# A change to a kernel

A Trainium2 kernel in raw Bass. Each change is traced through the code before it is run; then its result is given, and at the end why.

## The inputs

From the reference program:

~~~python
D_MODEL = 1024
BATCH = 1
SEQ = 256
DEPTH = 2
N_MIXERS = 4
F32 = jnp.float32
ROPE_THETA = 10000.0
DEEPNORM_ALPHA = (2.0 * DEPTH) ** 0.25
DEEPNORM_BETA = (8.0 * DEPTH) ** -0.25
LN_EPS = 1e-5
NEG_INF = -1e30
D_FF = ((8 * D_MODEL + 3 * 256 - 1) // (3 * 256)) * 256
RWKV_HEAD_DIM = 64
RWKV_HEADS = D_MODEL // RWKV_HEAD_DIM
RWKV_LORA_DECAY = 64
RWKV_LORA_ICLR = 64
RWKV_LORA_GATE = 128
RWKV_GN_EPS = 64e-5
GDN_HEAD_DIM = 128
GDN_HEADS = D_MODEL // GDN_HEAD_DIM
GDN_CONV = 4
GDN_CHUNK = 64
GDN_QKV = 3 * GDN_HEADS * GDN_HEAD_DIM
GDN_PROJ = 4 * GDN_HEADS * GDN_HEAD_DIM + 2 * GDN_HEADS
DIFF_HEADS = 8
DIFF_HEAD_DIM = D_MODEL // (2 * DIFF_HEADS)
ATTN_Q_BLOCK = 128
SWA_HEAD_DIM = 64
SWA_Q_HEADS = D_MODEL // SWA_HEAD_DIM
SWA_KV_HEADS = SWA_Q_HEADS // 8
SWA_WINDOW = 128
SWA_QKV = (SWA_Q_HEADS + 2 * SWA_KV_HEADS) * SWA_HEAD_DIM
N_META = 16
BLOCK = 128
SSD_HEADS = 8
SSD_HEAD_DIM = 64
SSD_D = SSD_HEADS * SSD_HEAD_DIM
SSD_GROUPS = 2
SSD_STATE = 64
def setup_inputs(seed=0):
    out = dict(first_inputs(seed))
    for name, value in second_inputs(seed + 1).items():
        if name != "x":
            out[name + "_2"] = value
    return out
def setup_inputs(seed=0):
    import zlib
    import numpy as np
    out = dict(_drawn_inputs(seed))
    spreads = {}
    factors = {'rwkv_w1': 8.0,
     'rwkv_w2': 8.0,
     'rwkv_a0': 5.752,
     'rwkv_k_k': 4.178,
     'rwkv_gn_g': 8.0,
     'rwkv_gn_b': 8.0,
     'gdn_norm_g': 8.0,
     'conv_b_2': 6.205,
     'd_skip_2': 8.0,
     'ssd_norm_g_2': 7.804,
     'fox_f_b_2': 27.984,
     'mla_q_norm_g_2': 8.0,
     'mla_kv_norm_g_2': 8.0}
    for name, (base, spread) in spreads.items():
        noise = np.random.default_rng([zlib.crc32(name.encode()), seed]).standard_normal(out[name].shape)
        drawn = base * np.exp(spread * noise) if base else spread * noise
        out[name] = jnp.asarray(drawn.astype(out[name].dtype))
    for name, factor in factors.items():
        out[name] = (out[name] * factor).astype(out[name].dtype)
    return out
~~~

## The kernel

This version passes the check below. Parts that the changes do not touch are left out, as marked.

~~~python
from contextlib import ExitStack
import numpy as np
import concourse.bass as bass
from concourse import mybir
ALU = mybir.AluOpType
ACT = mybir.ActivationFunctionType
F32 = mybir.dt.float32
F32R = mybir.dt.float32r
AX_X = mybir.AxisListType.X
P = 128
D = 1024
DT = D // P
SEQ = 256
# ... lines 14 to 20 left out
RING = 5
HIGHS = 3
# ... lines 23 to 25 left out
DECAY_SCALE = float(np.exp(-0.5))
# ... lines 27 to 32 stand in the diff
def _dense(name, layer, n_tiles, k_tiles):
# ... lines 34 to 93 left out
def param_columns():
    cols, at = {}, 0
    def add(name, n):
        nonlocal at
        cols[name] = at
        at += n
# ... lines 100 to 125 left out
def constants():
    parts, cols, at = [], {}, 0
    def add(name, a):
        nonlocal at
        a = np.asarray(a, np.float32)
        full = np.zeros((P, a.shape[1]), np.float32)
        full[: a.shape[0]] = a
        cols[name] = at
        at += a.shape[1]
        parts.append(full)
    i = np.arange(P)
# ... lines 137 to 145 stand in the diff
    lv = [(r // 2 ** (l + 1) == c // 2 ** (l + 1)) & (r // 2**l % 2 == 1) & (c // 2**l % 2 == 0) for l in range(7)]
    add("level0T", lv[0].T)
    for l in range(1, 7):
# ... lines 149 to 155 stand in the diff
    add("hsel8", np.concatenate([np.repeat(np.arange(8)[None, :] == j, P, 0) for j in range(8)], 1))
    add("reset64", np.broadcast_to((np.arange(SEQ) % 64 != 0)[None, :], (P, SEQ)))
    add("half", np.stack([i < 64, i >= 64], 1))
# ... lines 159 to 169 stand in the diff
        self.sent, self.taken, self.last = {}, {}, None
    def sig(self, sem):
        self.sent[sem] = self.sent.get(sem, 0) + 1
        self.last = (sem, self.sent[sem])
        return sem
    def nth(self, sem, n=1):
        self.taken[sem] = self.taken.get(sem, 0) + n
        return self.taken[sem]
def first_and_second_block(nc, stream, ada, params, consts, xin, cin, meta, out):
# ... lines 179 to 182 left out
    CC, _ = constants()
    nv, na, ng = nc.vector, nc.scalar, nc.gpsimd
    with ExitStack() as ctx:
        def sb(name, shape):
            return ctx.enter_context(nc.sbuf_tensor(name, shape, F32))
        def sem(name):
            return ctx.enter_context(nc.semaphore(name))
# ... lines 190 to 200 left out
        arena = over("arena", [P, SLOTS, DT, TALL], F32, arena_at)
# ... lines 202 to 206 left out
        con = sb("con", [P, CC["_n"]])
# ... lines 208 to 213 left out
        small = sb("small", [P, 3, TALL])
        silu_t = sb("silu_t", [P, 2, TALL])
        XX = sb("XX", [P, 4, 2, P])
        ZZ = sb("ZZ", [P, 4, P])
        TOK = sb("TOK", [P, 2, 3, P])
        AZ = sb("AZ", [P, 2, 2, P])
        PP = sb("PP", [P, 4, P])
# ... lines 221 to 226 stand in the diff
        slab_used = sem("slab_used")
        inputs_loaded, cond_loaded, consts_loaded = sem("inputs_loaded"), sem("cond_loaded"), sem("consts_loaded")
        ada_loaded = [sem(f"ada_loaded{n}") for n in range(HIGHS)]
        ada_used, first_piece, later_piece = sem("ada_used"), sem("first_piece"), sem("later_piece")
        piece_summed, ada_scaled = sem("piece_summed"), sem("ada_scaled")
# ... lines 232 to 237 left out
        vstep, astep, pool_step = sem("vector_step"), sem("scalar_step"), sem("pool_step")
        full = {r: [sem(f"bank{b}_full_for_{r}") for b in range(BANKS)] for r in ("vector", "scalar")}
        full_for_vector, full_for_scalar = full["vector"], full["scalar"]
        free = {r: [sem(f"bank{b}_free_by_{r}") for b in range(BANKS)] for r in ("vector", "scalar")}
# ... lines 242 to 246 left out
        square_added, base_ready, sums_ready = sem("square_added"), sem("residual_base_ready"), sem("base_sums_ready")
        shift_ready, shift_squared = sem("shift_ready"), sem("shift_squared")
        var_ready, std_ready = sem("var_ready"), sem("std_ready")
        normed, input_high_ready = sem("normed"), sem("input_high_ready")
        lerp_ready, lerp_used = sem("lerp_ready"), sem("lerp_used")
# ... lines 252 to 257 stand in the diff
        def square_sums(T):
# ... lines 259 to 261 left out
        def tl(i, j, T=SEQ, t0=0):
            return arena[:, i, j, t0:t0 + T]
        def pc(name, j=0, rows=P, width=1):
            return par[0:rows, PC[name] + j:PC[name] + j + width]
        def cm(name, w=P, off=0, rows=P, r0=0):
            return con[r0:rows, CC[name] + off:CC[name] + off + w]
        ident = cm("ident")
# ... lines 269 to 277 left out
        flat = lambda s, a, b: arena[:, s].rearrange("p j t -> p (j t)")[:, a:b]
# ... lines 279 to 284 left out
        MV = flat(3, 4 * TALL, 4 * TALL + 768).rearrange("p (n f) -> p n f", n=3)
        CB = flat(9, 0, 864).rearrange("p (g f) -> p g f", g=2)
        PKT = XX[:, :, :, :].rearrange("p a b f -> p (a b f)")[:, 0:864].rearrange("p (n f) -> p n f", n=2)
        def prob(h):
            return arena[:, 2, 4:7] if h % 2 else prob_even
# ... lines 290 to 295 stand in the diff
        block = ctx.enter_context(nc.Block())
        @block.sync
        def _(sp):
# ... lines 299 to 307 left out
            sp.dma_start(cond[:, :], cin).then_inc(cond_loaded, 16)
            for a in range(HIGHS):
                ada_slab(a)
            for dst, src in ((par[:, :], params), (arena[:, XAS, :, META:TALL], xin), (arena[:, US, :, 0:META], meta)):
                sp.dma_start(dst, src).then_inc(inputs_loaded, 16)
# ... lines 313 to 327 stand in the diff
                js = slice(4 * half, 4 * half + 4)
                sp.wait_ge(output_ready, 4 * half + 4)
                sp.dma_start(out[:, js], arena[:, US, js, META:TALL]).then_inc(stored, 16)
            sp.wait_ge(stored, 32)
        @block.tensor
        def _(eng):
            pe = Counts()
            prev = [None] * BANKS
            at, owed, given_back = [0], [], [0]
            def freed(b):
                r = prev[b] or "vector"
                n = pe.nth(free[r][b], 1 if prev[b] else 0)
                prev[b] = None
                return free[r][b], n
            def mm(o, l, r, start=True, stop_=True, hold=False):
                ins = nc.tensor.matmul(o, l, r, start=start, stop=stop_, skip_group_check=True)
                if owed and not hold:
                    ins.then_inc(owed.pop(0), 1)
                return ins
            def transpose_to(o, x, rows=P, hold=False):
                ins = nc.tensor.transpose(o, x, con[0:rows, CC["ident"]:CC["ident"] + rows])
                if owed and not hold:
                    ins.then_inc(owed.pop(0), 1)
                return ins
            def closing(b, reader):
                prev[b] = reader
                return full[reader][b]
            def told(b, reader):
                return full[reader][b]
# ... lines 357 to 517 left out
            def inverse(levels):
# ... lines 519 to 537 left out
            def sum_piece(n, b, ready):
                eng.wait_ge(ready, pe.nth(ready))
                eng.wait_ge(*freed(b))
                for f in range(DT):
                    m = mm(bank[b][:, f:f + 1], acc[:, n % 2, P * f:P * f + P], one[:, :], True, True, hold=f == 7)
                    if f == 7:
                        m.then_inc(piece_summed, 1)
                prev[b] = "vector"
# ... lines 546 to 549 left out
            B4 = [0, 1, 2, 3]
# ... lines 551 to 569 left out
            for n in range(8):
# ... lines 571 to 573 left out
                mm(bank[b][:, 0:SEQ], wk[0:64, :], small[0:64, 0, 0:SEQ], True, True, hold=True).then_inc(closing(b, "scalar"), 1)
                eng.wait_ge(*freed(b + 1))
# ... lines 576 to 581 stand in the diff
            eng.wait_ge(a2p, pe.nth(a2p))
            project("g2", 0, 8, 1, lambda k: small[:, 1, 0:SEQ], SEQ, B4, "scalar", final=True)
            left(PROJ_SLABS)
            eng.wait_ge(consts_loaded, 16)
# ... lines 586 to 588 left out
# ... lines 589 to 692 stand in the diff
            spread(small[0:16, 0, 0:SEQ], "hselT", 16, B4, told)
# ... lines 694 to 696 left out
            spread(small[0:16, 2, 0:SEQ], "hselT", 16, B4)
# ... lines 698 to 703 stand in the diff
            norm(SEQ)
            first_four("gdn", [("gdn_in", 0, n) for n in range(4)], SEQ, [told(b, "vector") for b in B4])
            prev[0:4] = ["scalar"] * 4
# ... lines 707 to 975 left out
        def _(eng):
# ... lines 977 to 1001 left out
            def scaled(a_slab):
                at = a_slab % HIGHS
                eng.wait_ge(ada_loaded[at], 16 * (a_slab // HIGHS + 1))
                for half in range(2):
                    k = 2 * (a_slab % PIECE_SLABS) + half
                    piece = a_slab // PIECE_SLABS
                    to = ada_ring[:, at, half] if k else acc[:, piece % 2]
                    if k == 0:
                        eng.wait_ge(piece_summed, piece - 1)
                    act(to, ada_ring[:, at, half], ACT.Copy, scale=cond[:, k:k + 1]).then_inc(a.sig(ada_scaled), 1)
# ... lines 1012 to 1039 left out
            def copies(n_tiles, banks, dst, func=ACT.Copy, T=SEQ, last=None, **kw):
                for n in range(n_tiles):
                    b = banks[n % len(banks)]
                    eng.wait_ge(full_for_scalar[b], a.nth(full_for_scalar[b]))
                    act(dst(n), bank[b][:, 0:T], func, **{k: v(n) for k, v in kw.items()}).then_inc(a.sig(last if last and n == n_tiles - 1 else free["scalar"][b]), 1)
# ... lines 1045 to 1047 left out
            B4 = [0, 1, 2, 3]
# ... lines 1049 to 1053 left out
            for n in range(8):
                for half, dst in ((0, 5), (1, 6)):
                    b = 2 * (n % 2) + half
                    eng.wait_ge(full_for_scalar[b], a.nth(full_for_scalar[b]))
                    act(tl(dst, n), bank[b][:, 0:SEQ], ACT.Sigmoid, bias=pc("a0" if half else "w0", n)).then_inc(a.sig(free["scalar"][b]), 1)
            for n in range(8):
                b = B4[n % 4]
# ... lines 1061 to 1067 stand in the diff
            eng.wait_ge(consts_loaded, 16)
            eng.wait_ge(v2a, a.nth(v2a))
            act(slot(9)[:, :, 0:SEQ], slot(2)[:, :, 0:SEQ], ACT.Square).then_inc(a.sig(a2p), 1)
# ... lines 1071 to 1101 stand in the diff
            act(slot(3)[:, :, 0:SEQ], slot(5)[:, :, 0:SEQ], ACT.Square).then_inc(a.sig(a2p), 1)
            eng.wait_ge(v2a, a.nth(v2a))
            act(small[0:16, 2, 0:SEQ], small[0:16, 2, 0:SEQ], ACT.Sqrt).then_inc(a.sig(a2v), 1)
            eng.wait_ge(ada_used, ADA_SLABS)
# ... lines 1106 to 1261 left out
        def _(eng):
            v = Counts()
            def over_tiles(ap, n, T):
                return ap.unsqueeze(1).to_broadcast([P, n, T])
# ... lines 1266 to 1373 left out
            def inverse(levels):
                for l in range(1, levels):
# ... lines 1376 to 1379 left out
                    for p in range(2):
                        eng.wait_ge(full_for_vector[2 + p], v.nth(full_for_vector[2 + p]))
                        first = 0 if l < levels - 1 else 1
# ... lines 1383 to 1385 left out
            def modulation(n, b):
                i, q = PIECES[n]
                at = slice(8 * q, 8 * q + 8)
                eng.wait_ge(piece_summed, n + 1)
                nv.tensor_tensor(mods[:, i, at], bank[b][:, 0:DT], pc(f"ada_b{i}", 8 * q, width=DT), ALU.add).then_inc(v.sig(free["vector"][b]), 1)
                eng.wait_ge(*v.last)
                nv.tensor_scalar(mod1[:, i, at], mods[:, i, at], 1.0, None, ALU.add).then_inc(v.sig(vstep), 1)
# ... lines 1393 to 1442 left out
            eng.wait_ge(lerp_used, v.nth(lerp_used))
# ... lines 1444 to 1449 stand in the diff
            eng.wait_ge(*v.last)
            eng.wait_ge(consts_loaded, 16)
            eng.wait_ge(a2v, v.nth(a2v))
            S = lambda i: slot(i)[:, :, 0:SEQ]
# ... lines 1454 to 1469 left out
            def pair(b, w_=512):
                return bank[b][:, 0:w_].rearrange("p (n f) -> p n f", n=2)
# ... lines 1472 to 1482 left out
            nv.scalar_tensor_tensor(out=S(5), in0=S(2), scalar=-1.0, in1=S(5), op0=ALU.mult, op1=ALU.mult).then_inc(v.sig(vstep), 1)
            nv.tensor_tensor(S(2), S(2), S(6), ALU.mult).then_inc(v.sig(vstep), 1)
            eng.wait_ge(*v.last)
            eng.wait_ge(a2v, v.nth(a2v))
# ... lines 1487 to 1530 stand in the diff
                shift, scale = mods[:, l, 8 * q:8 * q + 8], mod1[:, l, 8 * q + 8:8 * q + 16]
                nv.tensor_tensor(lnc[:, n, 0], g, scale, ALU.mult).then_inc(v.sig(vstep), 1)
                nv.tensor_tensor(lnc[:, n, 1], b, scale, ALU.mult).then_inc(v.sig(vstep), 1)
# ... lines 1534 to 1557 stand in the diff
# ... lines 1558 to 1613 left out
            def decay_rows():
                softplus(8, SEQ)
                R = lambda n: arena[0:8, 9, n, 0:SEQ]
                nv.tensor_scalar(R(6), R(7), cols[0:8, 48:49], -1.0, ALU.mult, ALU.mult).then_inc(v.sig(vstep), 1)
                eng.wait_ge(*v.last)
# ... lines 1619 to 1624 stand in the diff
# ... lines 1625 to 1659 left out
                nv.tensor_tensor(XX[:, :, 1], GM[:, :, 0:P], over_tiles(cm("level0T"), 4, P), ALU.mult).then_inc(v.sig(vstep), 1)
# ... lines 1661 to 1857 left out
    def padded(a, rows=P, width=P):
# ... lines 1859 to 1894 left out
    for at, (name, layer, n, k) in enumerate(m):
# ... lines 1896 to 1902 left out
        piece = x["ada_w"][i][:, D * q:D * q + D].reshape(PIECE_SLABS, 2, P, D)
# ... lines 1904 to 1906 left out
    cols = param_columns()
# ... lines 1908 to 1960 left out
~~~

## The check

Each version is built for the chip and then run in the instruction-level simulator with its race detector on. The run must end, and the outputs must be finite and agree with the reference within bounds. A version can fail by a data race, a semaphore race, a deadlock, NaN or inf, wrong values, a read of memory that it has not written, or a refusal by the build. The simulator fills memory that was never written with NaN and refuses most reads of bytes that still belong to an earlier tile.

## Change 1, to the kernel above

~~~diff
--- before.py
+++ after.py
@@ -27,6 +27,7 @@
 BANKS = 8
 PIECES = [(0, 1), (0, 0)] + [(0, q) for q in range(2, 6)] + [(1, q) for q in range(6)]
 FIRST = 2
+PROJECTION_PIECES = 3
 PIECE_SLABS = 4
 ADA_SLABS = len(PIECES) * PIECE_SLABS
 PROJ_SLABS = 14
@@ -137,9 +138,6 @@
     r, c = i[:, None], i[None, :]
     add("ident", r == c)
     add("ones", np.ones((P, P)))
-    chunk = r // 64 == c // 64
-    add("strict64", (r < c) & chunk)
-    add("incl64", (r <= c) & chunk)
     add("nstrict", -1.0 * (r < c))
     add("later_neg", NEG * (r > c))
     add("key_neg", NEG * (c > r))
@@ -149,7 +147,6 @@
         add(f"level{l}", lv[l])
     add("hsel", np.concatenate([(np.arange(16)[None, :] == 2 * j + r // 64) for j in range(8)], 1))
     add("hselT", np.concatenate([(np.arange(16)[:, None] == 2 * j + c // 64) for j in range(8)], 1))
-    add("sel12", np.concatenate([np.repeat(np.arange(12)[:, None] == h, P, 1) for h in range(12)], 1))
     add("mean", np.full((P, P), 1.0 / D))
     add("half_mean", np.full((P, P), 2.0 / D))
     add("sign12", np.where(np.arange(12) < 8, 1.0, -1.0)[:, None])
@@ -159,11 +156,21 @@
     add("half_fox", 64.0**-0.5 * np.stack([i < 64, i >= 64], 1))
     add("half_mla", 96.0**-0.5 * np.stack([i < 64, i >= 64], 1))
     add("quarter_mla", 96.0**-0.5 * np.stack([i // 32 == q for q in range(4)], 1))
+    cols["_late"] = at
+    add("sel12", np.concatenate([np.repeat(np.arange(12)[:, None] == h, P, 1) for h in range(12)], 1))
     freq = (10000.0 ** (-np.arange(0, 32, 2, dtype=np.float32) / 32)).astype(np.float32)
     ang = (freq[i % 16][:, None] * np.arange(TALL, dtype=np.float32)[None, :]).astype(np.float32)
     add("cos", np.cos(ang))
     add("sin", np.sin(ang) * np.where(i % 32 < 16, -1.0, 1.0)[:, None])
     cols["_n"] = at
+    s64, t64 = r % 64, np.arange(64)[None, :]
+    add("before64", s64 < t64)
+    add("until64", s64 <= t64)
+    add("first64", lv[0].T[s64[:, 0], 0:64])
+    for l in range(1, 6):
+        add(f"merge64_{l}", lv[l][s64[:, 0], 0:64])
+    add("ident64", s64 == t64)
+    cols["_all"] = at
     return cols, np.concatenate(parts, 1)
 class Counts:
     def __init__(self):
@@ -221,6 +228,7 @@
         cols = sb("cols", [P, 64])
         TC = sb("TC", [P, 3, 24])[:, :, :]
         prob_even = sb("prob_even", [P, 3, TALL])[:, :, :]
+        masks = prob_even.rearrange("p a t -> p (a t)")[:, 0:CC["_all"] - CC["_n"]]
         WL = sb("WL", [P, DT, 4])[:, :, :]
         bank = [ctx.enter_context(nc.psum_tensor(f"bank{b}", [P, 512], F32)) for b in range(BANKS)]
         slab_loaded = [sem(f"slab_loaded{s}") for s in range(RING)]
@@ -252,6 +260,14 @@
         v2p, a2p = sem("vector_result_for_tensor"), sem("scalar_result_for_tensor")
         v2a, a2v = sem("vector_result_for_scalar"), sem("scalar_result_for_vector")
         p2v = sem("tensor_done_for_vector")
+        masks_loaded, late_loaded = sem("compact_masks_loaded"), sem("late_constants_loaded")
+        scratch_done = sem("late_region_free")
+        unit_ready = [sem(f"unit_triangle_ready{g}") for g in range(2)]
+        turned_ready = [sem(f"turned_ready{g}") for g in range(2)]
+        middle_ready = [sem(f"middle_factor_ready{g}") for g in range(2)]
+        inverse_step = [sem(f"inverse_step{g}") for g in range(2)]
+        sides_ready, solved_ready = sem("solve_sides_ready"), sem("solved_ready")
+        state_ready = sem("chunk_state_ready")
         XAS, US = 0, 1
         def x_sums(half, T):
             return acc[:, 0, TALL * half:TALL * half + T]
@@ -290,6 +306,21 @@
         def decay_col(i, h, sn):
             return TC[0:sn, i, 12 + h:13 + h]
         GM = arena[:, 3].rearrange("p j t -> p (j t)")[:, 0:2048].rearrange("p (u f) -> p u f", u=4)
+        def mask64(name, w=64):
+            return masks[:, CC[name] - CC["_n"]:CC[name] - CC["_n"] + w]
+        GRAM = flat(3, 0, 2048).rearrange("p (g e c s f) -> p g e c s f", g=2, e=2, c=2, s=2)
+        XR = XX.rearrange("p a b f -> p (a b f)").rearrange("p (g e c x f) -> p g e c x f", g=2, e=2, c=2, x=2)
+        ZR = ZZ.rearrange("p a f -> p (a f)").rearrange("p (g u f) -> p g u f", g=2, u=4)
+        late = con[:, CC["_late"]:CC["_n"]]
+        TOKENS = (TOK, late[:, 0:768].rearrange("p (c n f) -> p c n f", c=2, n=3))
+        SIDES = (AZ, late[:, 768:1280].rearrange("p (c e f) -> p c e f", c=2, e=2))
+        SOLVED = (PP.rearrange("p (c e) f -> p c e f", c=2), late[:, 1280:1792].rearrange("p (c e f) -> p c e f", c=2, e=2))
+        FACTOR_BANKS = ((4, 5), (2, 3))
+        CHUNK_BANKS = ((6, 7), (4, 5))
+        def tokens_of(tau, cc):
+            return slice(P * tau + 64 * cc, P * tau + 64 * cc + 64)
+        def half_rows(h):
+            return slice(64 * h, 64 * h + 64)
         def xview(T):
             return TALL - T
         norm_of = {"mixer": 0, "ffn": 1}
@@ -313,15 +344,18 @@
             for a in range(HIGHS, FIRST * PIECE_SLABS):
                 ada_slab(a)
             slab(0)
-            sp.dma_start(con[:, :], consts).then_inc(consts_loaded, 16)
+            sp.dma_start(con[:, 0:CC["_late"]], consts[:, 0:CC["_late"]]).then_inc(consts_loaded, 16)
+            sp.dma_start(masks, consts[:, CC["_n"]:CC["_all"]]).then_inc(masks_loaded, 16)
             for s in range(1, RING):
                 slab(s)
             for s in range(RING, PROJ_SLABS + RING):
                 slab(s)
-                if s - RING < FIRST * PIECE_SLABS:
+                if s - RING < PROJECTION_PIECES * PIECE_SLABS:
                     ada_slab(FIRST * PIECE_SLABS + s - RING)
-            for a in range(2 * FIRST * PIECE_SLABS, ADA_SLABS):
+            for a in range((FIRST + PROJECTION_PIECES) * PIECE_SLABS, ADA_SLABS):
                 ada_slab(a)
+            sp.wait_ge(scratch_done, 1)
+            sp.dma_start(late, consts[:, CC["_late"]:CC["_n"]]).then_inc(late_loaded, 16)
             for s in range(PROJ_SLABS + RING, slabs):
                 slab(s)
             for half in range(2):
@@ -576,6 +610,7 @@
                 mm(bank[b + 1][:, 0:SEQ], wk[64:128, :], small[64:128, 0, 0:SEQ], True, True, hold=True).then_inc(closing(b + 1, "scalar"), 1)
             project("rwkv_r", 0, 8, 8, L[1], SEQ, B4, "scalar", ready=lerp_ready)
             owed.append(lerp_used)
+            sum_piece(FIRST, 6, later_piece)
             project("rwkv_v", 0, 8, 8, L[0], SEQ, B4, "scalar", ready=lerp_ready)
             owed.append(lerp_used)
             project("g1", 0, 1, 8, L[1], SEQ, [4], "scalar", ready=lerp_ready, final=True)
@@ -589,104 +624,180 @@
             row_sums(3, 5, "scalar", "hsel", 16)
             eng.wait_ge(v2p, pe.nth(v2p))
             spread(small[0:16, 2, 0:SEQ], "hselT", 16, B4)
-            for j in range(DT):
-                if j == 0:
-                    sum_piece(FIRST, 0, later_piece)
-                if j == 0:
-                    eng.wait_ge(v2p, pe.nth(v2p))
+            eng.wait_ge(masks_loaded, 16)
+            for g in range(2):
+                eng.wait_ge(*freed(g))
+                for u in range(4):
+                    mm(bank[g][:, 256 + 64 * u:256 + 64 * u + 64], ident, mask64("ident64"), True, True)
+            def turn_tokens(g, j):
                 for tau in range(2):
-                    ts = slice(P * tau, P * tau + P)
                     b = 4 + tau
                     eng.wait_ge(*freed(b))
                     for n, s in enumerate((8, 4, 6, 5)):
-                        m = transpose_to(bank[b][:, P * n:P * n + P], arena[:, s, j, ts], hold=n == 3)
+                        m = transpose_to(bank[b][:, P * n:P * n + P], arena[:, s, j, P * tau:P * tau + P], hold=n == 3)
                         if n == 3:
-                            m.then_inc(told(b, "scalar"), 1)
+                            m.then_inc(closing(b, "scalar"), 1)
+            def grams(g, j):
+                for b in (6, 7):
+                    eng.wait_ge(*freed(b))
+                for tau in range(2):
+                    for src in range(2):
+                        for cc in range(2):
+                            for e in range(2):
+                                ts, rows, o = tokens_of(tau, cc), half_rows(e), 256 * tau + P * src
+                                last = tau and src and cc
+                                m = mm(bank[6 + e][half_rows(cc), o:o + P], arena[rows, (6, 4)[src], j, ts],
+                                       arena[rows, 5:8:2, j, ts], True, True, hold=last)
+                                if last:
+                                    m.then_inc(closing(6 + e, "vector"), 1)
+            def turn_unit(g):
+                eng.wait_ge(unit_ready[g], pe.nth(unit_ready[g]))
                 for u in range(4):
-                    tau, e = u // 2, u % 2
-                    ts = slice(P * tau, P * tau + P)
-                    b = 6 + e
+                    for cc in range(2):
+                        rows = half_rows(cc)
+                        last = u == 3 and cc
+                        m = mm(bank[g][rows, 64 * u:64 * u + 64], XR[rows, g, u // 2, u % 2, 1], ident[rows, rows], True,
+                               True, hold=last)
+                        if last:
+                            m.then_inc(told(g, "scalar"), 1)
+            def middle(g, l):
+                if l == 1:
+                    eng.wait_ge(turned_ready[g], pe.nth(turned_ready[g]))
+                else:
+                    eng.wait_ge(inverse_step[g], pe.nth(inverse_step[g]))
+                for u in range(4):
+                    for cc in range(2):
+                        rows = half_rows(cc)
+                        last = u == 3 and cc
+                        m = mm(bank[g][rows, 64 * u:64 * u + 64], GRAM[rows, g, u // 2, u % 2, 0, 0:64],
+                               XR[rows, g, u // 2, u % 2, 0], True, True, hold=last)
+                        if last:
+                            m.then_inc(told(g, "vector"), 1)
+            def merged(g, l):
+                b = 2 + g
+                if l == 1:
                     eng.wait_ge(*freed(b))
-                    rows = slice(64 * e, 64 * e + 64)
-                    ra = arena[rows, 5:8:2, j, ts]
-                    mm(bank[b][:, 0:256], arena[rows, 6, j, ts], ra, True, True)
-                    mm(bank[b][:, 256:512], arena[rows, 4, j, ts], ra, True, True, hold=True).then_inc(closing(b, "vector"), 1)
-                for p in range(2):
-                    eng.wait_ge(v2p, pe.nth(v2p))
-                    eng.wait_ge(*freed(2 + p))
-                    for u in (2 * p, 2 * p + 1):
-                        m = transpose_to(bank[2 + p][:, P * (u % 2):P * (u % 2) + P], XX[:, u, 1], hold=u % 2)
-                        if u % 2:
-                            m.then_inc(told(2 + p, "vector"), 1)
-                inverse(6)
-                sum_piece(FIRST + 1 + j, 0, later_piece)
-                eng.wait_ge(a2p, pe.nth(a2p, 2))
-                eng.wait_ge(v2p, pe.nth(v2p, 2))
+                eng.wait_ge(middle_ready[g], pe.nth(middle_ready[g]))
+                for u in range(4):
+                    if l < 5:
+                        for cc in range(2):
+                            rows = half_rows(cc)
+                            mm(bank[b][rows, P * u:P * u + 64], XR[rows, g, u // 2, u % 2, 1], ZR[rows, g, u], True, True)
+                    for cc in range(2):
+                        rows = half_rows(cc)
+                        last = u == 3 and cc
+                        m = mm(bank[b][rows, P * u + 64:P * u + P], ZR[rows, g, u], XR[rows, g, u // 2, u % 2, 1], True,
+                               True, hold=last)
+                        if last:
+                            m.then_inc(told(b, "vector"), 1)
+            def solve_sides(g):
                 for tau in range(2):
-                    b = 4 + tau
+                    b = FACTOR_BANKS[g][tau]
                     eng.wait_ge(*freed(b))
                     for e in range(2):
-                        m = mm(bank[b][:, 64 * e:64 * e + 64], GM[:, 2 * tau + e, 256:384],
-                               TOK[:, tau, 0, 64 * e:64 * e + 64], True, True, hold=e)
-                        if e:
-                            m.then_inc(told(b, "scalar"), 1)
+                        for cc in range(2):
+                            rows = half_rows(cc)
+                            last = e and cc
+                            m = mm(bank[b][rows, 64 * e:64 * e + 64], GRAM[rows, g, e, tau, 1, 0:64],
+                                   TOKENS[g][rows, tau, 0, half_rows(e)], True, True, hold=last)
+                            if last:
+                                m.then_inc(told(b, "scalar"), 1)
+            def solve(g):
                 for tau in range(2):
-                    eng.wait_ge(a2p, pe.nth(a2p))
-                    b = 4 + tau
+                    b = FACTOR_BANKS[g][tau]
+                    eng.wait_ge(sides_ready, pe.nth(sides_ready))
+                    for e in range(2):
+                        for cc in range(2):
+                            rows = half_rows(cc)
+                            last = e and cc
+                            m = mm(bank[b][rows, P * e:P * e + P], XR[rows, g, e, tau, 1], SIDES[g][rows, tau, e], True,
+                                   True, hold=last)
+                            if last:
+                                m.then_inc(told(b, "scalar"), 1)
+            def chunk_results(g):
+                eng.wait_ge(solved_ready, pe.nth(solved_ready, 2))
+                for b in CHUNK_BANKS[g]:
                     eng.wait_ge(*freed(b))
-                    for e in range(2):
-                        m = mm(bank[b][:, P * e:P * e + P], XX[:, 2 * tau + e, 1], AZ[:, tau, e], True, True, hold=e)
-                        if e:
-                            m.then_inc(told(b, "scalar"), 1)
+                T_, S_ = TOKENS[g], SOLVED[g]
+                four = [(e, cc) for cc in range(2) for e in range(2)]
                 for tau in range(2):
-                    eng.wait_ge(a2p, pe.nth(a2p))
-                    b = tau
-                    eng.wait_ge(*freed(b))
-                    for e in range(2):
-                        u, o = 2 * tau + e, slice(64 * e, 64 * e + 64)
-                        mm(bank[b][o, 0:P], PP[:, u, 0:64], GM[:, u, P:2 * P], True, True)
-                        mm(bank[b][o, P:2 * P], PP[:, u, 64:128], GM[:, u, P:2 * P], True, False)
-                        m = mm(bank[b][o, P:2 * P], TOK[:, tau, 0, o], GM[:, u, 3 * P:4 * P], False, True, hold=e)
-                        if e:
-                            m.then_inc(closing(b, "vector"), 1)
-                    for cc in range(2):
-                        c = 2 * tau + cc
-                        if c == 3:
-                            continue
-                        b = (2, 3, 6)[c]
-                        eng.wait_ge(*freed(b))
-                        rows = slice(64 * cc, 64 * cc + 64)
-                        for e in range(2):
-                            u, o = 2 * tau + e, slice(64 * e, 64 * e + 64)
-                            mm(bank[b][o, 0:64], TOK[rows, tau, 2, o], PP[rows, u, 64:128], True, False)
-                            m = mm(bank[b][o, 0:64], TOK[rows, tau, 1, o], TOK[rows, tau, 0, o], False, True,
-                                   hold=e and c == 0)
-                            if e and c == 0:
-                                m.then_inc(closing(b, "vector"), 1)
-                            if c:
-                                m = mm(bank[b][o, 64:128], PP[rows, u, 0:64], TOK[rows, tau, 2, o], True,
-                                       True, hold=e)
-                                if e:
-                                    m.then_inc(closing(b, "vector"), 1)
+                    o = P * tau
+                    to = lambda e, cc, at: bank[CHUNK_BANKS[g][cc]][half_rows(e), at:at + 64]
+                    gram = lambda e, cc, src: GRAM[half_rows(cc), g, e, tau, src, 64:P]
+                    for e, cc in four:
+                        mm(to(e, cc, o), S_[half_rows(cc), tau, e, 0:64], gram(e, cc, 0), True, True)
+                    for e, cc in four:
+                        mm(to(e, cc, o + 64), S_[half_rows(cc), tau, e, 64:P], gram(e, cc, 0), True, False)
+                    for e, cc in four:
+                        last = tau and e and cc
+                        m = mm(to(e, cc, o + 64), T_[half_rows(cc), tau, 0, half_rows(e)], gram(e, cc, 1), False, True,
+                               hold=last)
+                        if last:
+                            m.then_inc(closing(CHUNK_BANKS[g][1], "vector"), 1)
+                    states = [(e, cc) for e, cc in four if 2 * tau + cc < 3]
+                    for e, cc in states:
+                        mm(to(e, cc, 256 + o), T_[half_rows(cc), tau, 2, half_rows(e)], S_[half_rows(cc), tau, e, 64:P],
+                           True, False)
+                    for e, cc in states:
+                        mm(to(e, cc, 256 + o), T_[half_rows(cc), tau, 1, half_rows(e)],
+                           T_[half_rows(cc), tau, 0, half_rows(e)], False, True)
+                    for e, cc in states:
+                        if tau or cc:
+                            last = tau and e
+                            m = mm(to(e, cc, 320 + o), S_[half_rows(cc), tau, e, 0:64],
+                                   T_[half_rows(cc), tau, 2, half_rows(e)], True, True, hold=last)
+                            if last:
+                                m.then_inc(closing(CHUNK_BANKS[g][0], "vector"), 1)
+            for i in range(DT // 2):
+                sum_piece(FIRST + 1 + 2 * i, 2, later_piece)
+                if i == 0:
+                    eng.wait_ge(v2p, pe.nth(v2p))
+                for g in range(2):
+                    grams(g, 2 * i + g)
+                    turn_tokens(g, 2 * i + g)
+                for g in range(2):
+                    turn_unit(g)
+                for l in range(1, 6):
+                    for g in range(2):
+                        middle(g, l)
+                    for g in range(2):
+                        merged(g, l)
+                    if l == 2:
+                        sum_piece(FIRST + 2 + 2 * i, 6, later_piece)
+                for g in range(2):
+                    eng.wait_ge(inverse_step[g], pe.nth(inverse_step[g]))
+                prev[2] = prev[3] = None
+                for g in range(2):
+                    solve_sides(g)
+                for g in range(2):
+                    solve(g)
+                for g in range(2):
+                    chunk_results(g)
             for c in (1, 2):
-                eng.wait_ge(v2p, pe.nth(v2p))
+                eng.wait_ge(state_ready, pe.nth(state_ready))
                 eng.wait_ge(*freed(c))
                 for j in range(DT):
-                    m = mm(bank[c][:, 64 * j:64 * j + 64], arena[:, 9, j, P * (c - 1):P * c],
-                           arena[:, 2, j, 192:256], True, True, hold=j == 7)
-                    if j == 7:
-                        m.then_inc(closing(c, "vector"), 1)
-            eng.wait_ge(v2p, pe.nth(v2p))
+                    for e in range(2):
+                        rows = half_rows(e)
+                        last = j == 7 and e
+                        m = mm(bank[c][rows, 64 * j:64 * j + 64], arena[rows, 9, j, 64 * (c - 1):64 * c],
+                               arena[rows, (3, 4)[c - 1], j, 0:64], True, True, hold=last)
+                        if last:
+                            m.then_inc(closing(c, "vector"), 1)
+            eng.wait_ge(state_ready, pe.nth(state_ready))
             for j in range(DT):
                 b = B4[j % 4]
                 eng.wait_ge(*freed(b))
                 if j >= 4:
                     eng.wait_ge(v2p, pe.nth(v2p))
                 for c in (1, 2, 3):
-                    m = mm(bank[b][:, 64 * c:64 * c + 64], arena[:, (3, 4, 6)[c - 1], j, 0:P],
-                           tl(7, j)[:, 64 * c:64 * c + 64], True, True, hold=c == 3)
-                    if c == 3:
-                        m.then_inc(told(b, "vector"), 1)
+                    for e in range(2):
+                        rows = half_rows(e)
+                        last = c == 3 and e
+                        m = mm(bank[b][rows, 64 * c:64 * c + 64], arena[rows, (3, 4, 6)[c - 1], j, 0:64],
+                               tl(7, j)[rows, 64 * c:64 * c + 64], True, True, hold=last)
+                        if last:
+                            m.then_inc(told(b, "vector"), 1)
             eng.wait_ge(v2p, pe.nth(v2p, 4))
             row_sums(5, 4, "scalar", "hsel", 16)
             eng.wait_ge(a2p, pe.nth(a2p))
@@ -698,6 +809,7 @@
             spread(small[0:16, 1, 0:SEQ], "hselT", 16, B4)
             eng.wait_ge(v2p, pe.nth(v2p))
             sum_piece(len(PIECES) - 1, 0, later_piece)
+            eng.wait_ge(late_loaded, 16)
             out_projection("rwkv_out", 0, 8, lambda k: tl(5, k), SEQ)
             norm(SEQ)
             ffn("ffn_in", "ffn_in", "ffn_out", 0, SEQ, FT)
@@ -1061,7 +1173,12 @@
                 eng.wait_ge(full_for_scalar[b], a.nth(full_for_scalar[b]))
                 act(tl(7, n), bank[b][:, 0:SEQ], ACT.Copy).then_inc(a.sig(free["scalar"][b]), 1)
                 scaled(FIRST * PIECE_SLABS + n)
-            copies(8, B4, lambda n: tl(8, n))
+            for n in range(8):
+                b = B4[n % 4]
+                eng.wait_ge(full_for_scalar[b], a.nth(full_for_scalar[b]))
+                act(tl(8, n), bank[b][:, 0:SEQ], ACT.Copy).then_inc(a.sig(free["scalar"][b]), 1)
+                if n % 2:
+                    scaled((FIRST + 2) * PIECE_SLABS + n // 2)
             eng.wait_ge(full_for_scalar[4], a.nth(full_for_scalar[4]))
             act(small[:, 1, 0:SEQ], bank[4][:, 0:SEQ], ACT.Sigmoid).then_inc(a.sig(a2p), 1)
             copies(8, B4, lambda n: tl(US, n, SEQ, META), last=a2v)
@@ -1071,31 +1188,35 @@
             eng.wait_ge(v2a, a.nth(v2a))
             act(small[0:16, 2, 0:SEQ], small[0:16, 2, 0:SEQ], ACT.Sqrt).then_inc(a.sig(a2v), 1)
             eng.wait_ge(full_for_scalar[5], a.nth(full_for_scalar[5]))
-            act(small[0:16, 1, 0:SEQ], bank[5][0:16, 0:SEQ], ACT.Copy).then_inc(a.sig(free["scalar"][5]), 1)
+            act(small[0:16, 1, 0:SEQ], bank[5][0:16, 0:SEQ], ACT.Copy).then_inc(a.sig(astep), 1)
             eng.wait_ge(v2a, a.nth(v2a))
             act(slot(3)[:, :, 0:SEQ], slot(9)[:, :, 0:SEQ], ACT.Exp, scale=-DECAY_SCALE).then_inc(a.sig(a2v), 1)
             eng.wait_ge(v2a, a.nth(v2a))
             act(slot(5)[:, :, 0:SEQ], slot(5)[:, :, 0:SEQ], ACT.Exp, scale=-DECAY_SCALE).then_inc(a.sig(a2v), 1)
             act(slot(9)[:, :, 0:SEQ], slot(9)[:, :, 0:SEQ], ACT.Exp, scale=DECAY_SCALE).then_inc(a.sig(a2v), 1)
-            for j in range(DT):
-                s0 = (2 * FIRST + j) * PIECE_SLABS
-                for tau in range(2):
-                    b = 4 + tau
-                    eng.wait_ge(full_for_scalar[b], a.nth(full_for_scalar[b]))
-                    act(TOK[:, tau], bank[b][:, 0:384].rearrange("p (n f) -> p n f", n=3), ACT.Copy).then_inc(a.sig(astep), 1)
-                    act(AZ[:, tau, :, 0:64], bank[b][:, 384:512].rearrange("p (n f) -> p n f", n=2), ACT.Copy).then_inc(a.sig(a2p), 1)
-                scaled(s0)
-                scaled(s0 + 1)
-                for tau in range(2):
-                    b = 4 + tau
-                    eng.wait_ge(full_for_scalar[b], a.nth(full_for_scalar[b]))
-                    act(AZ[:, tau, :, 64:128], bank[b][:, 0:P].rearrange("p (n f) -> p n f", n=2), ACT.Copy).then_inc(a.sig(a2p), 1)
-                for tau in range(2):
-                    b = 4 + tau
-                    eng.wait_ge(full_for_scalar[b], a.nth(full_for_scalar[b]))
-                    act(PP[:, 2 * tau:2 * tau + 2], bank[b][:, 0:256].rearrange("p (n f) -> p n f", n=2), ACT.Copy).then_inc(a.sig(a2p), 1)
-                scaled(s0 + 2)
-                scaled(s0 + 3)
+            for i in range(DT // 2):
+                piece = FIRST + PROJECTION_PIECES + 2 * i
+                for g in range(2):
+                    for tau in range(2):
+                        b = 4 + tau
+                        eng.wait_ge(full_for_scalar[b], a.nth(full_for_scalar[b]))
+                        act(TOKENS[g][:, tau], bank[b][:, 0:384].rearrange("p (n f) -> p n f", n=3), ACT.Copy).then_inc(a.sig(astep), 1)
+                        act(SIDES[g][:, tau, :, 0:64], bank[b][:, 384:512].rearrange("p (n f) -> p n f", n=2), ACT.Copy).then_inc(a.sig(free["scalar"][b]), 1)
+                for g in range(2):
+                    eng.wait_ge(full_for_scalar[g], a.nth(full_for_scalar[g]))
+                    act(XR[:, g, :, :, 0], bank[g][:, 0:256].rearrange("p (e c f) -> p e c f", e=2, c=2), ACT.Copy).then_inc(a.sig(turned_ready[g]), 1)
+                for s in range(PIECE_SLABS * piece, min(PIECE_SLABS * (piece + 2), ADA_SLABS)):
+                    scaled(s)
+                for g in range(2):
+                    for tau in range(2):
+                        b = FACTOR_BANKS[g][tau]
+                        eng.wait_ge(full_for_scalar[b], a.nth(full_for_scalar[b]))
+                        act(SIDES[g][:, tau, :, 64:P], bank[b][:, 0:P].rearrange("p (n f) -> p n f", n=2), ACT.Copy).then_inc(a.sig(sides_ready), 1)
+                for g in range(2):
+                    for tau in range(2):
+                        b = FACTOR_BANKS[g][tau]
+                        eng.wait_ge(full_for_scalar[b], a.nth(full_for_scalar[b]))
+                        act(SOLVED[g][:, tau], bank[b][:, 0:256].rearrange("p (n f) -> p n f", n=2), ACT.Copy).then_inc(a.sig(solved_ready), 1)
             eng.wait_ge(full_for_scalar[4], a.nth(full_for_scalar[4]))
             act(small[0:16, 0, 0:SEQ], bank[4][0:16, 0:SEQ], ACT.Copy, scale=1.0 / 64).then_inc(a.sig(a2p), 1)
             eng.wait_ge(v2a, a.nth(v2a, 4))
@@ -1444,6 +1565,7 @@
             lerp(0, 3)
             eng.wait_ge(lerp_used, v.nth(lerp_used))
             lerp(2, 2)
+            modulation(FIRST, 6)
             eng.wait_ge(lerp_used, v.nth(lerp_used))
             lerp(5, 3)
             nv.tensor_scalar(cols[:, 8:16], par[:, PC["k_a"]:PC["k_a"] + 8], -1.0, 1.0, ALU.mult, ALU.add).then_inc(v.sig(vstep), 1)
@@ -1487,44 +1609,61 @@
             nv.tensor_tensor(S(6), S(2), S(9), ALU.mult).then_inc(v.sig(vstep), 1)
             nv.tensor_tensor(S(4), S(4), S(9), ALU.mult).then_inc(v.sig(v2p), 1)
             eng.wait_ge(*v.last)
-            nv.memset(S(9), 0.0).then_inc(v.sig(vstep), 1)
-            for j in range(DT):
-                if j == 0:
-                    modulation(FIRST, 0)
-                for u in range(4):
-                    b = 6 + u % 2
+            eng.wait_ge(masks_loaded, 16)
+            def four_units(ap, w):
+                return ap.unsqueeze(1).to_broadcast([P, 4, w])
+            def masked(g):
+                for e in range(2):
+                    eng.wait_ge(full_for_vector[6 + e], v.nth(full_for_vector[6 + e]))
+                    gram = bank[6 + e][:, :].rearrange("p (n f) -> p n f", n=4)
+                    nv.tensor_tensor(GRAM[:, g, e].rearrange("p c s f -> p (c s) f"), gram,
+                                     four_units(mask64("before64", P), P), ALU.mult).then_inc(v.sig(vstep), 1)
+                    nv.tensor_tensor(XR[:, g, e, :, 1], gram[:, 0:4:2, 0:64], over_tiles(mask64("first64"), 2, 64),
+                                     ALU.mult).then_inc(v.sig(free["vector"][6 + e]), 1)
+                eng.wait_ge(*v.last)
+                x = XR[:, g, :, :, 1]
+                nv.tensor_tensor(x, x, bank[g][:, 256:512].rearrange("p (e c f) -> p e c f", e=2, c=2),
+                                 ALU.add).then_inc(v.sig(unit_ready[g]), 1)
+            def middle(g, l):
+                eng.wait_ge(full_for_vector[g], v.nth(full_for_vector[g]))
+                nv.tensor_tensor(ZR[:, g], bank[g][:, 0:256].rearrange("p (u f) -> p u f", u=4),
+                                 four_units(mask64(f"merge64_{l}"), 64), ALU.mult).then_inc(v.sig(middle_ready[g]), 1)
+            def merged(g, l):
+                eng.wait_ge(full_for_vector[2 + g], v.nth(full_for_vector[2 + g]))
+                first = 0 if l < 5 else 1
+                x = XR[:, g].rearrange("p e c x f -> p (e c) x f")[:, :, first:2]
+                y = bank[2 + g][:, :].rearrange("p (u x f) -> p u x f", u=4, x=2)[:, :, first:2]
+                nv.tensor_tensor(x, x, y, ALU.add).then_inc(v.sig(inverse_step[g]), 1)
+            def chunk_results(g, j):
+                for cc in (1, 0):
+                    b = CHUNK_BANKS[g][cc]
                     eng.wait_ge(full_for_vector[b], v.nth(full_for_vector[b]))
-                    nv.tensor_tensor(GM[:, u].rearrange("p (n f) -> p n f", n=2), pair(b),
-                                          over_tiles(cm("strict64", 256), 2, 256), ALU.mult).then_inc(v.sig(free["vector"][b]), 1)
-                eng.wait_ge(*v.last)
-                nv.tensor_tensor(XX[:, :, 1], GM[:, :, 0:P], over_tiles(cm("level0T"), 4, P), ALU.mult).then_inc(v.sig(vstep), 1)
-                eng.wait_ge(*v.last)
-                for p in range(2):
-                    x = XX[:, 2 * p:2 * p + 2, 1]
-                    nv.tensor_tensor(x, x, over_tiles(ident, 2, P), ALU.add).then_inc(v.sig(v2p), 1)
-                for p in range(2):
-                    eng.wait_ge(full_for_vector[2 + p], v.nth(full_for_vector[2 + p]))
-                    nv.tensor_copy(XX[:, 2 * p:2 * p + 2, 0], pair(2 + p, 256)).then_inc(v.sig(v2p), 1)
-                inverse(6)
-                modulation(FIRST + 1 + j, 0)
-                for tau in range(2):
-                    eng.wait_ge(full_for_vector[tau], v.nth(full_for_vector[tau]))
-                    nv.tensor_tensor(tl(7, j)[:, P * tau:P * tau + P], tl(7, j)[:, P * tau:P * tau + P],
-                                          bank[tau][:, 0:P], ALU.add).then_inc(v.sig(vstep), 1)
-                    nv.tensor_copy(tl(5, j)[:, P * tau:P * tau + P], bank[tau][:, P:2 * P]).then_inc(v.sig(free["vector"][tau]), 1)
-                    for cc in range(2):
+                    got = bank[b][:, 0:256].rearrange("p (c q f) -> p c q f", c=2, q=2)
+                    mine = lambda s: tl(s, j).rearrange("p (c h f) -> p c h f", c=2, h=2)[:, :, cc]
+                    nv.tensor_tensor(mine(7), mine(7), got[:, :, 0], ALU.add).then_inc(v.sig(vstep), 1)
+                    nv.tensor_copy(mine(5), got[:, :, 1]).then_inc(v.sig(vstep), 1)
+                    for tau in range(2):
                         c = 2 * tau + cc
-                        if c == 3:
-                            continue
-                        b = (2, 3, 6)[c]
-                        eng.wait_ge(full_for_vector[b], v.nth(full_for_vector[b]))
-                        if c:
-                            for e in range(2):
-                                o = slice(64 * e, 64 * e + 64)
-                                nv.tensor_tensor(arena[o, 9, j, P * (c - 1) + 64 * e:P * (c - 1) + 64 * e + 64],
-                                                      bank[b][o, 64:128], con[o, CC["ident"] + 64 * e:CC["ident"] + 64 * e + 64],
-                                                      ALU.add).then_inc(v.sig(vstep), 1)
-                        nv.tensor_copy(arena[:, 2, j, 64 * c:64 * c + 64], bank[b][:, 0:64]).then_inc(v.sig(free["vector"][b]), 1)
+                        if c in (1, 2):
+                            nv.tensor_tensor(tl(9, j)[:, 64 * (c - 1):64 * c], bank[b][:, 320 + P * tau:384 + P * tau],
+                                             mask64("ident64"), ALU.add).then_inc(v.sig(vstep), 1)
+                    if cc:
+                        nv.tensor_copy(tl(2, j)[:, 64:P], bank[b][:, 256:320]).then_inc(v.sig(free["vector"][b]), 1)
+                    else:
+                        nv.tensor_copy(mine(2), bank[b][:, 256:512].rearrange("p (c h f) -> p c h f", c=2, h=2)[:, :, 0]).then_inc(v.sig(free["vector"][b]), 1)
+            for i in range(DT // 2):
+                modulation(FIRST + 1 + 2 * i, 2)
+                for g in range(2):
+                    masked(g)
+                for l in range(1, 6):
+                    for g in range(2):
+                        middle(g, l)
+                    for g in range(2):
+                        merged(g, l)
+                    if l == 2:
+                        modulation(FIRST + 2 + 2 * i, 6)
+                for g in range(2):
+                    chunk_results(g, 2 * i + g)
             eng.wait_ge(*v.last)
             for n, l, q in ((0, 0, 3), (1, 1, 0), (2, 1, 3)):
                 g, b = gain_and_bias(n)
@@ -1534,24 +1673,15 @@
                 eng.wait_ge(*v.last)
                 nv.tensor_tensor(lnc[:, n, 1], lnc[:, n, 1], shift, ALU.add).then_inc(v.sig(vstep), 1)
             eng.wait_ge(*v.last)
-            for s in (3, 4, 6):
-                nv.memset(arena[:, s, :, 0:P], 0.0).then_inc(v.sig(vstep), 1)
+            nv.memset(cols[:, 63:64], 0.0).then_inc(v.sig(scratch_done), 1)
             H = lambda c: arena[:, 2, :, 64 * c:64 * c + 64]
-            state = arena[:, 2, :, 192:256]
             wl = lambda c: WL[:, :, c:c + 1].to_broadcast([P, DT, 64])
-            eng.wait_ge(*v.last)
             for c in range(3):
-                if c == 0:
-                    nv.tensor_tensor(state, H(0), wl(0), ALU.mult).then_inc(v.sig(v2p), 1)
-                else:
+                if c:
                     eng.wait_ge(full_for_vector[c], v.nth(full_for_vector[c]))
                     nv.tensor_tensor(H(c), H(c), bank[c][:, :].rearrange("p (n f) -> p n f", n=DT), ALU.add).then_inc(v.sig(free["vector"][c]), 1)
                     eng.wait_ge(*v.last)
-                    nv.tensor_tensor(state, H(c), wl(c), ALU.mult).then_inc(v.sig(v2p if c == 1 else vstep), 1)
-                eng.wait_ge(*v.last)
-                for e in range(2):
-                    o = slice(64 * e, 64 * e + 64)
-                    nv.tensor_copy(arena[o, (3, 4, 6)[c], :, 64 * e:64 * e + 64], arena[o, 2, :, 192:256]).then_inc(v.sig(v2p if c == 2 and e else vstep), 1)
+                nv.tensor_tensor(arena[:, (3, 4, 6)[c], :, 0:64], H(c), wl(c), ALU.mult).then_inc(v.sig(state_ready), 1)
             for j in range(DT):
                 b = j % 4
                 eng.wait_ge(full_for_vector[b], v.nth(full_for_vector[b]))
@@ -1619,6 +1749,7 @@
                 for c in range(2):
                     cs = slice(P * c, P * c + P)
                     nv.tensor_tensor_scan(R(4)[:, cs], cm("ones", P, 0, 8), R(6)[:, cs], 0.0, ALU.mult, ALU.add).then_inc(v.sig(vstep), 1)
+            eng.wait_ge(late_loaded, 16)
             for n in range(24):
                 convolve(n, n % 4, XX[:, n % 4].rearrange("p a f -> p (a f)"), SEQ, "gdn_conv", 24)
                 if n == 5:
~~~

### Trace

1. Hunks in order.
 - Constants: `strict64`/`incl64` go, `sel12` moves behind `_late`, and compact 64-wide masks stand after `_n`.
 - Views: `masks` over `prob_even`; `GRAM`, `XR`, `ZR`; `late` scratch in `con`; bank tables.
 - Twelve names of new semaphores or lists.
 - SP: split constant load, three projection pieces, and a late load behind `scratch_done`.
 - PE: `sum_piece(FIRST, 6)` after `rwkv_r`; two-tile loop; 64-row state matmuls.
 - Scalar: four more `scaled` calls; the bank 5 copy increments `astep`; two-tile loop.
 - Vector: `modulation(FIRST, 6)`, two-tile loop, direct state writes, `late_loaded` wait.

2. Sizes. With `META:TALL` spanning SEQ and N_META 16, TALL is 272. Masks: 3·64 + 5·64 + 64 = 576 columns against 816 in `prob_even`. Late region: 12·128 + 2·272 = 2080, and 768+512+512 = 1792 is used. `GRAM` takes 2048 of slot 3's 2176; `XR` is 1024 = 4·2·128; `ZR` is 512. `con` shrinks by 256 columns, so space does not grow.

3. Ada slabs. SP sends 0..7, then 8..19 (`s - RING < 12`, with 14 trips available), then 20..47. Scalar scales 8..15 with the `tl(7)` copies, 16..19 at odd n of the `tl(8)` copies, then 20..27, 28..35, 36..43 and 44..47 through the `min`. Each slab appears once.

4. Can `scaled` deadlock on `piece_summed, piece - 1`? Piece 4 needs 3: pieces 0, 1, 2, the last summed after `rwkv_r`. At i=0 piece 5 needs 4 (piece 3, top of the trip) and piece 6 needs 5 (piece 4, at l==2). PE reaches l==2 after `turned_ready`, which scalar issues before scaling. At i=3 piece 11 needs 10, reached by the top `sum_piece(9)`. Ada 19 follows `slab(16)`, so slab 11 must be used. Scalar has freed every bank of the v projection before it blocks there, so PE can finish that projection. The slab numbering itself is left out.

5. `owed.append(lerp_used)` now stands before `sum_piece`. Its f=0 matmul takes the increment. The Trainium skill says matmuls complete in program order, so it still means `rwkv_r` has finished. Vector has issued `lerp(2, 2)` before `modulation(FIRST, 6)` blocks, and PE needs only the earlier lerp to reach that sum. No cycle.

6. Does the lost `free["scalar"][5]` increment starve `freed(5)`? It depends on whether `row_sums` closes or tells; its body is left out. The bank 4 sibling `row_sums(5, 4, "scalar", ...)` is answered by `a2p`, without any free, which fits telling. Then the old increment was surplus, and with the new `closing(b, "scalar")` it would have let a wait pass early. The overwrite of bank 5 is ordered anyway: the i==0 `v2p` wait follows vector's waits for exps that scalar issues after that copy.

7. Banks 4 and 5. `turn_tokens(0)` closes scalar; `turn_tokens(1)` waits for the SIDES copy's free; `solve_sides(0)` waits for the second free. That also covers both TOKENS sets before use. `solve` waits `sides_ready` 1..4 in scalar's order. `chunk_results(1)` waits `solved_ready`, closes vector, and vector frees both banks before the next `turn_tokens`.

8. Banks 6 and 7. Grams 0, grams 1, the piece sum and chunk 0 each take the preceding vector free. For the gram, bank 6+e uses row tile e only, and `last` fires on the final write to each bank. In `chunk_results`, bank cc receives row tile cc only. Elsewhere row tile and output half coincide, so two row tiles land in different quadrants of a bank.

9. Banks 2 and 3. `merged(g,1)` calls `freed`; later levels follow `inverse_step` through `middle`. `prev[2] = prev[3] = None` comes after both `inverse_step` waits. The next `sum_piece(..., 2)` follows `solved_ready` for both groups.

10. Does the identity in banks 0 and 1, columns 256:512, survive? Later `start=True` writes clear bits and leave data outside their output, and those writes stay in 0:256. No piece sum uses bank 0 or 1 within the loop. Vector reads the identity after a gram matmul that follows it, and PE writes the bank again only after `unit_ready[g]`.

11. Accumulation. `to(e, cc, o + 64)` starts for four distinct bank/half pairs, and all four accumulate before another start. The state pairs do likewise. At tau=0 cc=0 the 320 column is skipped; vector reads it only for c=1 (cc=1, 320:384) and c=2 (cc=0, 448:512). Bank cc=1 has no tau=1 states, so closing it at the gram accumulate is its true last write.

12. Inverse algebra. X1 is upper; `turn_unit` makes X0 its transpose; Z = mask(A·X0); slot 0 gains X1ᵀZ = X0Z and slot 1 gains ZᵀX1, its transpose. Levels 1..5 close 64-row blocks, and l=5 writes only slot 1, the one read. The mask pair `before64`/`until64` matches gram columns from slots 5 and 7.

13. Reuse of buffers. Vector's Z for level l+1 follows its wait on `merged` at l. GRAM and XR at trip i+1 follow vector's waits on both chunk results. Scalar overwrites TOKENS only after a PE transpose issued behind the old readers.

14. State phase. Slots 3, 4, 6 columns 0:64 are fully written in both halves, so the removed memsets are not needed; slot 9 columns 0:128 are fully written as well. PE waits `state_ready` 1, 2, 3, and vector increments three times. Each 64-row product equals the old block-diagonal one.

15. Late load. `scratch_done` follows vector's waits on every chunk result, hence all scratch readers. Slabs 14..18 precede that SP wait, so nothing upstream starves. PE waits `late_loaded` before the out projection and vector before `convolve`. Whether column 63 of `cols` is live, and whether left-out code uses the removed masks, is not printed.

16. Operands: each vector op has at most one PSUM input, and PE operands share start rows. `ZZ.rearrange` and `PP.rearrange` act on tensors directly, a supported form.

17. Weighing: no fault is certain. The riskiest access is the scratch in `late`, closed by `sp.wait_ge(scratch_done, 1)`; next is the bank 5 count, consistent with the printed siblings. The forecast is a pass.

Verdict before the run: it passes the check (chance of passing: 80 in 100).

### Result

The version passed the check. It also gave the right result on a Trainium2 chip.

## Why change 1 passed

A near version failed with a data race:

~~~text
PsumBankConflict: PSUM bank conflict (core 0): PE WRITE(bank5) and the earlier Activation READ(bank5) both use PSUM bank 5, partitions 0-31, and nothing orders them: the earlier instruction is Activation instruction #86 and engine PE is only synchronized with Activation instructions through #84.
Prior Instruction I-17429 : ACT Activation out=[dt.float32@AZ_set+256:[[512, 128], [128, 2], [1, 64]]] in=[dt.float32@bank5_set+384:[[512, 128], [1, 128]], 0, 1, 0] func=ActivationFunctionType.Copy  update:S[bank5_free_by_scalar]++1
[cut]
~~~

From that version to this one:

~~~diff
--- before.py
+++ after.py
@@ -714,7 +714,5 @@
                                    True, hold=last)
                             if last:
-                                m.then_inc(closing(b, "scalar"), 1)
-                    if g == 1:
-                        prev[b] = None
+                                m.then_inc(told(b, "scalar"), 1)
             def chunk_results(g):
                 eng.wait_ge(solved_ready, pe.nth(solved_ready, 2))
@@ -1191,5 +1189,5 @@
             act(small[0:16, 2, 0:SEQ], small[0:16, 2, 0:SEQ], ACT.Sqrt).then_inc(a.sig(a2v), 1)
             eng.wait_ge(full_for_scalar[5], a.nth(full_for_scalar[5]))
-            act(small[0:16, 1, 0:SEQ], bank[5][0:16, 0:SEQ], ACT.Copy).then_inc(a.sig(free["scalar"][5]), 1)
+            act(small[0:16, 1, 0:SEQ], bank[5][0:16, 0:SEQ], ACT.Copy).then_inc(a.sig(astep), 1)
             eng.wait_ge(v2a, a.nth(v2a))
             act(slot(3)[:, :, 0:SEQ], slot(9)[:, :, 0:SEQ], ACT.Exp, scale=-DECAY_SCALE).then_inc(a.sig(a2v), 1)
~~~

The easiest place to break was the count of `bank5_free_by_scalar`. The old code never consumed scalar frees of bank 5 in the token loop: its scalar-bound matmuls used `told`, so `freed(b)` took nothing. The change makes `turn_tokens` use `m.then_inc(closing(b, "scalar"), 1)`, so every scalar free now counts. Here the `small[0:16, 1, 0:SEQ]` copy therefore signals something else: it uses `a.sig(astep)`.

In the near version that copy still raised `free["scalar"][5]`. The one wait in `turn_tokens(1, ...)` for bank 5 was then met by this older increment. The message fits: the unordered read is the `AZ` copy from bank 5 at column 384, Activation #86, while PE was synchronized only through #84. Counting back through the `TOK` copy of bank 5, #84 is likely the `AZ` copy of bank 4, whose count had no surplus. The PE write is likely the second group's transpose into bank 5; its instruction is cut off.

The near version's `closing` in `solve` would also owe bank 4 a third scalar free per trip where only two are sent, likely a hang (the message shown does not report it). `told` removes that. The skill page on PSUM says a TensorE write and a ScalarE read of one bank and quadrant at once collide on the chip.

The trace in hindsight. The forecast was right. Step 6 decided it: it named the surplus increment and that it "would have let a wait pass early", which the near run shows. Step 7 supplied the per-trip free counts of banks 4 and 5.

Step 1 is false: "Twelve names of new semaphores or lists". The hunk adds ten names, six single semaphores and four lists of two, fourteen semaphores in all.

Step 6 inferred from the bank 4 sibling that the left-out `row_sums` tells rather than closes; the pass and the near message settle that the increment was surplus. Step 4 left the slab numbering open and step 15 left column 63 of `cols` and the removed masks open; the pass shows no fault there. No second fault was named.

To carry over. When a hand-off changes from `told` to `closing`, so that a later `freed` consumes a per-bank count, list every increment of that semaphore since the start, including copies outside the loop, and match each to one wait.
